# A change to a kernel

A Trainium2 kernel in Tile. Each change is traced through the code before it is run; then its result is given, and at the end why.

## The inputs

From the reference program:

~~~python
D_MODEL = 2048
BATCH = 1
SEQ = 512
DEPTH = 1
ATTN_WIDTH = D_MODEL // 2
HEAD_DIM_ATTN = 128
N_HEADS_ATTN = ATTN_WIDTH // HEAD_DIM_ATTN
DILATION_PATTERNS = ((128, 1), (512, 4), (2048, 16))
RET_WIDTH = D_MODEL // 2
N_HEADS_RET = 4
RET_V_DIM = RET_WIDTH // N_HEADS_RET
RET_QK_DIM = RET_V_DIM // 2
RET_CHUNK = 128
MIX_WIDTH = ATTN_WIDTH + RET_WIDTH
IN_SPLIT_SIZES = (ATTN_WIDTH, ATTN_WIDTH, ATTN_WIDTH, ATTN_WIDTH,
                  N_HEADS_RET * RET_QK_DIM, N_HEADS_RET * RET_QK_DIM, RET_WIDTH, RET_WIDTH)
IN_PROJ_WIDTH = sum(IN_SPLIT_SIZES)
IN_SPLIT_IDX = tuple(int(i) for i in np.cumsum(IN_SPLIT_SIZES)[:-1])
NORM_EPS = 1e-6
MASK_VALUE = -1e30
kernel_name = "hybrid_dilated_attn_retention_encoder"
_drawn_inputs = setup_inputs
def setup_inputs(seed: int = 0) -> dict:
    key = jax.random.key(seed)
    ks = jax.random.split(key, 10)
    f32 = jnp.float32
    x = jax.random.normal(ks[0], (BATCH, SEQ, D_MODEL), f32)
    c = jax.random.normal(ks[1], (BATCH, D_MODEL), f32)
    norm_gain = 1.0 + 0.02 * jax.random.normal(ks[2], (DEPTH, D_MODEL), f32)
    w_ada = 0.5 * D_MODEL ** -0.5 * jax.random.normal(ks[3], (DEPTH, D_MODEL, 3 * D_MODEL), f32)
    b_ada = 0.02 * jax.random.normal(ks[4], (DEPTH, 3 * D_MODEL), f32)
    w_in = D_MODEL ** -0.5 * jax.random.normal(ks[5], (DEPTH, D_MODEL, IN_PROJ_WIDTH), f32)
    w_out = MIX_WIDTH ** -0.5 * jax.random.normal(ks[6], (DEPTH, MIX_WIDTH, D_MODEL), f32)
    gamma = 1.0 - jnp.exp2(-5.0 - jnp.arange(N_HEADS_RET, dtype=f32))
    base_logit = jnp.log(gamma) - jnp.log1p(-gamma)
    ret_decay_logit_f = base_logit[None] + 0.1 * jax.random.normal(ks[7], (DEPTH, N_HEADS_RET), f32)
    ret_decay_logit_b = base_logit[None] + 0.1 * jax.random.normal(ks[8], (DEPTH, N_HEADS_RET), f32)
    final_gain = 1.0 + 0.02 * jax.random.normal(ks[9], (D_MODEL,), f32)
    return {"x": x, "c": c, "norm_gain": norm_gain, "w_ada": w_ada, "b_ada": b_ada,
            "w_in": w_in, "w_out": w_out, "ret_decay_logit_f": ret_decay_logit_f,
            "ret_decay_logit_b": ret_decay_logit_b, "final_gain": final_gain}
def setup_inputs(seed=0):
    import zlib
    import numpy as np
    out = dict(_drawn_inputs(seed))
    spreads = {}
    factors = {'norm_gain': 8.0, 'b_ada': 3.662, 'final_gain': 2.789}
    for name, (base, spread) in spreads.items():
        noise = np.random.default_rng([zlib.crc32(name.encode()), seed]).standard_normal(out[name].shape)
        drawn = base * np.exp(spread * noise) if base else spread * noise
        out[name] = __import__('jax').numpy.asarray(drawn.astype(out[name].dtype))
    for name, factor in factors.items():
        out[name] = (out[name] * factor).astype(out[name].dtype)
    return out
~~~

## The kernel

This version passes the check below. Parts that the changes do not touch are left out, as marked.

~~~python
import math
from contextlib import ExitStack
import concourse.bass as bass
import concourse.tile as tile
from concourse import mybir
from concourse.masks import make_identity
from concourse._compat import with_exitstack
F32 = mybir.dt.float32
F32R = mybir.dt.float32r
I32 = mybir.dt.int32
AF = mybir.ActivationFunctionType
ALU = mybir.AluOpType
AX = mybir.AxisListType
PSUM = bass.MemoryType.PSUM
P = 128
D = 2048
S = 512
NT = S // P
NK = D // P
HD = 128
N_HEADS_A = 8
RET_V = 256
EPS = 1e-6
SLOPES = [2.0 ** (-8.0 * (h + 1.0) / N_HEADS_A) for h in range(N_HEADS_A)]
SCALE = HD ** -0.5
MASK = -1e30
TW = 2 * S - P
OFF = S - P
OFF_QA, OFF_KA, OFF_VA, OFF_ZA = 0, 1024, 2048, 3072
OFF_QR, OFF_KR, OFF_VR, OFF_ZR = 4096, 4608, 5120, 6144
UC = 256
CHUNKS = [1, 2, 2, 3, 4, 4]
N_PERSIST = 2
MORE_AT, MORE = 2, 5
ADA_SPAN = 0.65
TAB_SPAN = 16
WARM = 4, 1, 1
FIRST_W = OFF_KA + UC
LAG = 3
RAW, RAW1, WB, LOOK, LEAD, LEAD0, LEAD1, EB, YB = 3, 3, 3, 2, 4, 2, 8, 1, 22
LINE = 16
GR = 2
GATE_RATE = 0.9
N_FIRST = 13
AR = 3
@with_exitstack
def trunk_kernel(ctx, tc, x, c, norm_gain, w_ada, b_ada, w_in, w_out, dec_f, dec_b, final_gain, out):
    nc = tc.nc
    x2, o2 = x[0], out[0]
    wi, wo, wa = w_in[0], w_out[0], w_ada[0]
    const = ctx.enter_context(tc.tile_pool(name="const", bufs=1))
    wp = ctx.enter_context(tc.tile_pool(name="wp", bufs=2))
    psP = ctx.enter_context(tc.tile_pool(name="psP", bufs=4, space=PSUM))
    psA = ctx.enter_context(tc.tile_pool(name="psA", bufs=3, space=PSUM))
    psM = ctx.enter_context(tc.tile_pool(name="psM", bufs=1, space=PSUM))
    small = ctx.enter_context(tc.tile_pool(name="small", bufs=8))
    def bank(pool, nm):
        return pool.tile([P, 512], F32, tag="b", name=nm)
    turn = [0]
    def bank4(nm):
        turn[0] += 1
        return bank(psA if turn[0] % 4 else psM, nm)
    def f32(ap):
        return ap.bitcast(F32)
    early = {"on": True, "n": 0, "lead": LEAD0}
    def raw_tile():
        early["n"] += 1
        if early["on"] and early["n"] % 2 == 0:
            return aap.tile([P, 1024], F32, tag="raw1", name="raw1", bufs=RAW1)
        return wp.tile([P, 1024], F32, tag="raw", name="raw", bufs=RAW)
    def rsqrt_mean(dst, ss, inv_n, n):
        ms = small.tile([P, 4], F32, tag="ms", name="ms")
        nc.vector.tensor_scalar(ms[:, :n], ss, inv_n, EPS, op0=ALU.mult, op1=ALU.add)
        nc.gpsimd.tensor_tensor(dst, ms[:, :n], mhalf[:, :n], op=ALU.pow)
    def mm3(o, lh, ll, rh, rl, start, stop, swap=False):
        nc.tensor.matmul(o, lh, rh, start=start, stop=False, skip_group_check=True)
        for a, b in ((ll, rh), (lh, rl)) if swap else ((lh, rl), (ll, rh)):
            nc.tensor.matmul(o, a, b, start=False, stop=stop and b is (rl if swap else rh), skip_group_check=True)
    hp_scope = ExitStack()
    hp = hp_scope.enter_context(tc.tile_pool(name="hp", bufs=1, side="right"))
    hh = [hp.tile([P, S], F32R, name=f"hh{k}") for k in range(NK)]
    groups = [range(sum(CHUNKS[:i]), sum(CHUNKS[: i + 1])) for i in range(len(CHUNKS))]
    xt_tiles = {i: hp.tile([P, len(g), S], F32, tag=f"g{i}", name=f"xT{i}") for i, g in enumerate(groups) if i}
    xT = {k: xt_tiles[i][:, k - groups[i][0], :] for i in xt_tiles for k in groups[i]}
    hl = [None] * NK
    xn_scope = ExitStack()
    aap = xn_scope.enter_context(tc.tile_pool(name="aap", bufs=2, side="right"))
    x3_scope = ExitStack()
    x3p = x3_scope.enter_context(tc.tile_pool(name="x3p", bufs=1, side="right"))
    x_scope = ExitStack()
    xp = x_scope.enter_context(tc.tile_pool(name="xp", bufs=1, side="right"))
    c_row = xp.tile([NK, P], F32, name="c_row")
    bg_row = xp.tile([48, P], F32, name="bg_row")
    raw0 = [xp.tile([P, NK, P], F32, name=f"raw0{b}") for b in range(2)]
    xn = [(x3p if t == 3 else xp).tile([P, D], F32, name=f"xt{t}") for t in range(NT)]
    def load0(q, b, i):
        q.dma_start(
            raw0[b][:, i * 8 : (i + 1) * 8],
            wa[i * 8 * P : (i + 1) * 8 * P, b * D : b * D + P].rearrange("(a p) f -> p a f", p=P),
        )
    nc.gpsimd.dma_start(c_row, c.rearrange("b (k p) -> (b k) p", p=P))
    for q, t, a, b in ((nc.scalar, 0, 0, 1024), (nc.sync, 0, 1024, D), (nc.scalar, 1, 0, D), (nc.scalar, 2, 0, D)):
        q.dma_start(xn[t][:, a:b], x2[t * P : (t + 1) * P, a:b])
    for i in range(2):
        for b in range(2):
            load0(nc.sync, b, i)
    nc.sync.dma_start(xn[3], x2[3 * P : S, :])
    raw_w = raw_tile()
    nc.sync.dma_start(raw_w[:, : 2 * UC], wi[0:P, FIRST_W : FIRST_W + 2 * UC])
    ssx = const.tile([P, NT, 2], F32, name="ssx")
    rsx = const.tile([P, NT], F32, name="rsx")
    ident = const.tile([P, P], F32, name="ident")
    make_identity(nc, ident)
    ones = const.tile([P, P], F32, name="ones")
    nc.gpsimd.memset(ones, 1.0)
    ones_r = const.tile([P, 1], F32R, name="ones_r")
    mhalf = const.tile([P, 4], F32, name="mhalf")
    nc.gpsimd.memset(mhalf, -0.5)
    mln2 = const.tile([P, 1], F32, name="mln2")
    nc.gpsimd.memset(mln2, -math.log(2.0))
    nc.gpsimd.dma_start(bg_row[0:32, :], b_ada[:, 0 : 2 * D].rearrange("b (k p) -> (b k) p", p=P))
    nc.gpsimd.dma_start(bg_row[32:48, :], norm_gain.rearrange("b (k p) -> (b k) p", p=P))
    ct = const.tile([P, NK], F32, name="ct")
    ce = const.tile([P, NK], F32, name="ce")
    av = const.tile([P, NK], F32, name="av")
    sv = const.tile([P, NK], F32, name="sv")
    md = const.tile([P, 2 * NK], F32, name="md")
    pin = tc.keep_in_program_order
    marks = {}
    def after(ins, ref):
        tc.add_manual_dep(
            ins.ins,
            ref.ins.name,
            mybir.DependencyInfo(mybir.DependencyClass.NoSync, mybir.DependencyReason.DATA),
            reason="after",
        )
    def conv(src, n, at, pin_low=None):
        both = wp.tile([P, 1024 + 128], F32R, tag="w", name="w", bufs=WB)
        hi, lo = both[:, at : at + 512], both[:, at + 512 : at + 1024]
        dh, dl = hi[:, :n], lo[:, :n]
        if len(src.shape) == 3:
            dh = dh.rearrange("p (k f) -> p k f", k=src.shape[1])
            dl = dl.rearrange("p (k f) -> p k f", k=src.shape[1])
        c1 = nc.scalar.copy(dh, src)
        if pin_low is not None:
            pin_low.append(lambda: pin(nc.vector.tensor_tensor(dl, src, f32(dh), op=ALU.subtract)))
            pin(c1)
            return hi, lo
        c2 = nc.vector.tensor_tensor(dl, src, f32(dh), op=ALU.subtract)
        marks["split"] = c2
        marks["conv"] = marks.get("conv", 0) + 1
        if marks["conv"] < 3:
            after(c1, marks["hh"])
            after(c2, marks["hl"])
        return hi, lo
    def make_h(k, nk, k_first):
        tmp = aap.tile([P, S], F32, tag="ht", name="ht", bufs=4)
        a, b = av[:, k : k + 1], sv[:, k : k + 1]
        ins = nc.scalar.activation(hh[k], xT[k], AF.Identity, scale=a, bias=b)
        if k_first == 1:
            marks["hh"] = ins
            nc.vector.tensor_scalar(tmp, xT[k], a, b, op0=ALU.mult, op1=ALU.add)
        else:
            nc.scalar.activation(tmp, xT[k], AF.Identity, scale=a, bias=b)
        tmps[k] = tmp
    def make_hl(k, nk, k_first):
        if k == k_first:
            i = [g[0] for g in groups].index(k)
            new = hp.tile([P, nk, S], F32R, tag=f"g{i}", name=f"hl{k}")
            for j in range(nk):
                hl[k + j] = new[:, j, :]
        nc.vector.tensor_tensor(hl[k], tmps[k], f32(hh[k]), op=ALU.subtract)
    tmps = {}
    def h_pieces(k0, nk):
        return [(lambda f=f, k=k: f(k, nk, k0)) for f in (make_h, make_hl) for k in range(k0, k0 + nk)]
    def ada_pieces(k0, nk):
        n = nk * P
        acc = aap.tile([P, 2, 4 * P], F32, tag="aacc", name="aacc")
        npc = 2048 // (2 * n)
        raws = {}
        def load(kr):
            raw = aap.tile([P, 2048], F32, tag="araw", name="araw", bufs=AR)
            rv = raw[:, : npc * 2 * n].rearrange("p (a b f) -> p a b f", a=npc, b=2)
            src = wa[kr * P : (kr + npc) * P, 0 : 2 * D].rearrange(
                "(a p) (b f) -> p a b f", p=P, b=2
            )[:, :, :, k0 * P : k0 * P + n]
            for b in range(2):
                nc.sync.dma_start(rv[:, :, b], src[:, :, b])
            raws[kr] = rv
        def add(kr):
            rv = raws[kr]
            for a in range(npc):
                if kr + a == 0:
                    first = nc.scalar.activation(acc[:, :, :n], rv[:, a], AF.Copy, scale=ct[:, 0:1])
                    if k0 in (1, 3):
                        after(first, marks["hh"])
                else:
                    ins = nc.vector.scalar_tensor_tensor(
                        acc[:, :, :n], rv[:, a], ct[:, kr + a : kr + a + 1], acc[:, :, :n],
                        op0=ALU.mult, op1=ALU.add,
                    )
                    if k0 in (1, 3) and kr + a == 1:
                        after(ins, marks["hl"])
        def sums():
            ks = slice(k0, k0 + nk)
            sl = slice(NK + k0, NK + k0 + nk)
            if k0 == 1:
                ps = bank(psM, "psm")
                for b in range(2):
                    for j in range(nk):
                        nc.tensor.matmul(
                            ps[:, b * nk + j : b * nk + j + 1], acc[:, b, j * P : (j + 1) * P], ones[:, 0:1],
                            start=b + j == 0, stop=b + j == nk, skip_group_check=True,
                        )
                nc.vector.tensor_tensor(sv[:, ks], ps[:, 0:nk], bg[:, ks], op=ALU.add)
                nc.vector.tensor_tensor(av[:, ks], ps[:, nk : 2 * nk], bg[:, sl], op=ALU.add)
                marks["hl"] = nc.vector.tensor_tensor(
                    av[:, ks], av[:, ks], bg[:, 32 + k0 : 32 + k0 + nk], op=ALU.mult
                )
                return
            for b in range(2):
                if b == 0 or nk > 2:
                    ps = bank(psM, "psm")
                    o = 0
                for j in range(nk):
                    cs = slice(o + j * P, o + (j + 1) * P)
                    nc.tensor.transpose(ps[:, cs], acc[:, b, j * P : (j + 1) * P], ident)
                for j in range(nk):
                    junk = aap.tile([P, P], F32, tag="junk", name="junk")
                    col = b * NK + k0 + j
                    cs = slice(o + j * P, o + (j + 1) * P)
                    nc.scalar.activation(junk, ps[:, cs], AF.Identity, accum_out=md[:, col : col + 1])
                o += nk * P
            nc.vector.tensor_tensor(sv[:, ks], md[:, ks], bg[:, ks], op=ALU.add)
            nc.vector.tensor_tensor(av[:, ks], md[:, sl], bg[:, sl], op=ALU.add)
            nc.vector.tensor_tensor(av[:, ks], av[:, ks], bg[:, 32 + k0 : 32 + k0 + nk], op=ALU.mult)
        krs = list(range(0, NK, npc))
        def step(i):
            if i >= AR:
                add(krs[i - AR])
            if i < len(krs):
                load(krs[i])
        return (
            [(lambda i=i: step(i)) for i in range(len(krs) + AR)]
            + [sums]
            + h_pieces(k0, nk)
        )
    bg = const.tile([P, 48], F32, name="bg")
    def turn_rows():
        pin(nc.tensor.transpose(ps0[:, 64:112], bg_row, ident[0:48, 0:48]))
    def rows():
        pin(nc.vector.tensor_copy(bg, ps0[:, 64:112]))
        pin(nc.vector.tensor_scalar_add(bg[:, 16:32], bg[:, 16:32], 1.0))
    def silu_c_pe():
        pin(nc.tensor.transpose(ps0[:, 0:NK], c_row, ident[0:NK, 0:NK]))
    def silu_c():
        pin(nc.scalar.activation(ce, ps0[:, 0:NK], AF.Exp, scale=-1.0))
        pin(nc.vector.tensor_scalar_add(ce, ce, 1.0))
        pin(nc.vector.reciprocal(ce, ce))
        pin(nc.vector.tensor_tensor(ct, ps0[:, 0:NK], ce, op=ALU.mult))
    psa = bank(psA, "psa")
    psk = bank(psA, "psk")
    ps0 = bank(psA, "ps0")
    psk3 = bank(psM, "psk3")
    row0 = xp.tile([1, 2 * P], F32, name="row0")
    def sums0(b, i):
        for a in range(8 * i, 8 * i + 8):
            pin(
                nc.tensor.matmul(
                    psa[0:1, b * P : (b + 1) * P], ct[:, a : a + 1], raw0[b][:, a, :],
                    start=a + b == 0, stop=a == NK - 1, skip_group_check=True,
                )
            )
    def sums0_turned():
        pin(nc.scalar.copy(row0, psa[0:1, 0 : 2 * P]))
        for b in range(2):
            pin(nc.tensor.transpose(psa[:, 256 + b : 257 + b], row0[:, b * P : (b + 1) * P], ident[0:1, 0:1]))
    def shift_scale0():
        pin(nc.vector.tensor_tensor(sv[:, 0:1], psa[:, 256:257], bg[:, 0:1], op=ALU.add))
        pin(nc.vector.tensor_tensor(av[:, 0:1], psa[:, 257:258], bg[:, NK : NK + 1], op=ALU.add))
        pin(nc.vector.tensor_tensor(av[:, 0:1], av[:, 0:1], bg[:, 32:33], op=ALU.mult))
    def squares_a(t):
        sa = xp.tile([P, 1024], F32, tag="sqa", name="sqa")
        marks["sq"] = pin(nc.scalar.activation(sa, xn[t][:, 0:1024], AF.Square, accum_out=ssx[:, t, 0:1]))
    def squares(t):
        sd = aap.tile([P, 1024], F32, tag="aacc", name="sqd")
        v = xn[t][:, 1024:2048]
        pin(nc.vector.tensor_tensor_reduce(sd, v, v, 1.0 / D, EPS, ALU.mult, ALU.add, ssx[:, t, 1:2]))
    def factor(t):
        ms = small.tile([P, 1], F32, tag="ms1", name="ms1", bufs=2)
        pin(
            nc.vector.scalar_tensor_tensor(
                ms, ssx[:, t, 0:1], 1.0 / D, ssx[:, t, 1:2], op0=ALU.mult, op1=ALU.add
            )
        )
        nc.gpsimd.tensor_tensor(rsx[:, t : t + 1], ms, mhalf[:, 0:1], op=ALU.pow)
    def scaled(t, a, b):
        v = xn[t][:, a:b]
        marks["sc"] = pin(nc.vector.tensor_scalar_mul(v, v, rsx[:, t : t + 1]))
    psx = {}
    def k0_part(t):
        o = psk3[:, 0:P] if t == 3 else psk[:, t * P : (t + 1) * P]
        pin(nc.tensor.transpose(o, xn[t][:, 0:P], ident))
    BANKS = (1, 5), (5, 8), (8, 12), (12, 16)
    def turned(t, b, late=False):
        ps = psx[t, b] = bank(psM if late else psP, "psx")
        for k in range(*BANKS[b]):
            j = k - BANKS[b][0]
            ins = nc.tensor.transpose(ps[:, j * P : (j + 1) * P], xn[t][:, k * P : (k + 1) * P], ident)
            if not late:
                pin(ins)
    def evacuated(t, b, eng, late=False):
        k0, k1 = BANKS[b]
        for i, g in enumerate(groups):
            lo, hi = max(g[0], k0), min(g[-1] + 1, k1)
            if i and lo < hi:
                dst = xt_tiles[i][:, lo - g[0] : hi - g[0], t * P : (t + 1) * P]
                src = psx[t, b][:, (lo - k0) * P : (hi - k0) * P].rearrange("p (k f) -> p k f", k=hi - lo)
                marks[eng] = eng(dst, src)
                if not late:
                    pin(marks[eng])
    act, dve = nc.scalar.copy, nc.vector.tensor_copy
    hl[0] = hp.tile([P, 1, S], F32R, tag="g0", name="hl0")[:, 0, :]
    tmp0 = aap.tile([P, S], F32, tag="ht", name="ht", bufs=4)
    def h0_high(cols, src):
        marks["hh"] = pin(nc.scalar.activation(hh[0][:, cols], src, AF.Identity, scale=av[:, 0:1], bias=sv[:, 0:1]))
    def h0_sum(cols, src):
        pin(nc.vector.tensor_scalar(tmp0[:, cols], src, av[:, 0:1], sv[:, 0:1], op0=ALU.mult, op1=ALU.add))
    def h0_low(cols):
        marks["hl"] = pin(nc.vector.tensor_tensor(hl[0][:, cols], tmp0[:, cols], f32(hh[0][:, cols]), op=ALU.subtract))
    def warm(n, ps):
        for _ in range(n):
            o = ps[:, 128:512].rearrange("p (a f) -> p a f", a=3)
            pin(nc.tensor.matmul(o, ones, ident.unsqueeze(1).to_broadcast([P, 3, P]), start=True, stop=True))
    A, B = slice(0, 3 * P), slice(3 * P, S)
    warm(WARM[0], psk3)
    squares_a(0)
    squares(0)
    factor(0)
    silu_c_pe()
    scaled(0, 0, P)
    scaled(0, P, 1024)
    silu_c()
    warm(WARM[1], psk3)
    k0_part(0)
    turned(0, 0)
    turned(0, 1)
    scaled(0, 1024, D)
    turned(0, 2)
    turned(0, 3)
    evacuated(0, 0, act)
    evacuated(0, 1, act)
    for t in (1, 2):
        squares_a(t)
        squares(t)
        factor(t)
    warm(WARM[2], psk3)
    turn_rows()
    sums0(0, 0)
    evacuated(0, 2, act)
    evacuated(0, 3, act)
    for t in (1, 2):
        scaled(t, 0, P)
        scaled(t, P, 1024)
        k0_part(t)
        turned(t, 0)
        turned(t, 1)
        evacuated(t, 0, act)
        evacuated(t, 1, act)
        sums0(t % 2, t // 2)
    sums0(1, 1)
    scaled(1, 1024, D)
    scaled(2, 1024, D)
    rows()
    squares_a(3)
    squares(3)
    factor(3)
    turned(1, 2)
    sums0_turned()
    pinned = []
    first_w = conv(raw_w[:, : 2 * UC], 2 * UC, LINE, pinned)
    shift_scale0()
# ... lines 383 to 398 left out
    def last_rows(b):
        if b == 1:
            v = xn[3][:, 1024:D]
            after(nc.vector.tensor_scalar_mul(v, v, rsx[:, 3:4]), marks["sc"])
        turned(3, b, True)
        evacuated(3, b, dve if b else act, True)
    late = [lambda b=b: last_rows(b) for b in range(4)]
    x_scope.close()
    dlt = const.tile([P, TW], F32, name="dlt")
    lcn = const.tile([P, TW], F32, name="lcn")
    lg = const.tile([P, 8], F32, name="lg")
    nlg = const.tile([P, 8], F32, name="nlg")
    def table_pieces(scratch):
        V = nc.vector
# ... lines 413 to 415 left out
        def p0():
            nc.gpsimd.iota(ti, pattern=[[1, TW]], base=-OFF, channel_multiplier=-1)
            V.tensor_copy(dlt, ti)
            nc.scalar.activation(lcn, dlt, AF.Abs)
        def p1():
            V.tensor_single_scalar(t2, lcn, 256.0, op=ALU.is_le)
            V.tensor_single_scalar(lcn, lcn, 64.0, op=ALU.is_le)
        def p2():
            V.tensor_single_scalar(ti, ti, 15, op=ALU.bitwise_and)
            V.scalar_tensor_tensor(lcn, ti, 0.0, lcn, op0=ALU.is_equal, op1=ALU.add)
        def p3():
            V.tensor_single_scalar(ti, ti, 3, op=ALU.bitwise_and)
            V.scalar_tensor_tensor(t2, ti, 0.0, t2, op0=ALU.is_equal, op1=ALU.mult)
        def p4():
            V.tensor_tensor(lcn, lcn, t2, op=ALU.add)
            V.tensor_scalar(t2, lcn, 2.0, math.log(2.0), op0=ALU.is_equal, op1=ALU.mult)
        def p5():
            V.tensor_scalar(tf, lcn, 3.0, math.log(3.0), op0=ALU.is_equal, op1=ALU.mult)
            V.tensor_tensor(t2, t2, tf, op=ALU.add)
        def p6():
            V.tensor_scalar(tf, lcn, 0.0, MASK, op0=ALU.is_equal, op1=ALU.mult)
            V.tensor_tensor(lcn, t2, tf, op=ALU.add)
        def p7():
# ... lines 439 to 441 left out
            e8 = small.tile([P, 8], F32, tag="e8", name="e8", bufs=1)
            z8 = small.tile([P, 8], F32, tag="z8", name="z8", bufs=1)
            q8 = small.tile([P, 8], F32, tag="q8", name="q8", bufs=1)
# ... lines 445 to 459 left out
    gap = ctx.enter_context(tc.tile_pool(name="gap", bufs=1))
    gap.tile([P, 24], F32, name="gap")
    yp = ctx.enter_context(tc.tile_pool(name="yp", bufs=YB))
    ytiles = [None] * NK
    def y_new(k):
        ytiles[k] = yp.tile([P, S], F32, tag="y", name=f"y{k}")
        return ytiles[k]
# ... lines 467 to 469 left out
    place = {"T": LINE, "N": 0}
    def shared_conv(ats, c0s, k0, nk):
        m = len(c0s)
        lo_c = min(c0s)
        st = {}
        def ld():
            if k0 == 0 and lo_c == FIRST_W:
                assert m == 2
            elif "raw" not in st:
                raw = raw_tile()
                rv = raw[:, : nk * m * UC].rearrange("p (k f) -> p k f", k=nk)
                nc.sync.dma_start(
                    rv,
                    wi[k0 * P : (k0 + nk) * P, lo_c : lo_c + m * UC].rearrange("(k p) f -> p k f", p=P),
                )
                st["raw"] = rv
        def cv(j):
            off = (c0s[j] - lo_c) // UC
            if nk == 1:
                if k0 == 0 and lo_c == FIRST_W:
                    st[0] = first_w
                if off // 2 not in st:
                    a, b = off // 2 * 512, min(off // 2 * 512 + 512, m * UC)
                    st[off // 2] = conv(st["raw"][:, 0, a:b], b - a, ats[j])
                w = st[off // 2]
                o = off % 2 * UC
                return w[0][:, o : o + UC], w[1][:, o : o + UC]
            return conv(st["raw"][:, :, off * UC : (off + 1) * UC], nk * UC, ats[j])
        return [(ld, lambda j=j: cv(j)) for j in range(m)]
    def run_queue():
        while queue:
            f = queue.pop(0)
            if f is None:
                return
            f()
# ... lines 505 to 520 left out
    def flush_one():
        item, wt = pending.pop(0)
        item["mm"](wt)
        if not hold_queue:
            run_queue()
    def flush():
        while loaded or pending:
            feed(None)
    def unit_items(mode, c0, k0, nk, pss, start, stop, post, cvf=None, leave=False):
        items = []
        hold = {}
        ks = list(range(k0, k0 + nk))
        for a in range(0, nk, 2):
            kk = ks[a : a + 2]
            def ld(a=a):
                m = min(4, nk - a)
                raw = raw_tile()
                nc.sync.dma_start(
                    raw[:, : m * UC].rearrange("p (k f) -> p k f", k=m),
                    wi[(k0 + a) * P : (k0 + a + m) * P, c0 : c0 + UC].rearrange(
                        "(k p) f -> p k f", p=P
                    ),
                )
                hold["raw", a] = raw
            def cv(a=a, kk=kk):
                raw = hold["raw", a // 4 * 4]
                at = 0 if leave and a + 2 >= nk else place[mode]
                return conv(raw[:, (a % 4) * UC : (a % 4 + len(kk)) * UC], len(kk) * UC, at)
            def mm(wt, kk=kk, last=(a + 2 >= nk)):
# ... lines 550 to 554 left out
                if mode == "T":
                    for ft in range(2):
                        fs = slice(ft * P, (ft + 1) * P)
                        for j, k in enumerate(kk):
                            mm3(
                                ps[ft], wh[:, j, fs], wl[:, j, fs], hh[k], hl[k],
                                start and k == k0, stop and k == k0 + nk - 1, k == 0,
                            )
                else:
                    for t in range(NT):
                        o = ps[t // 2][:, (t % 2) * UC : (t % 2 + 1) * UC]
                        ts = slice(t * P, (t + 1) * P)
                        for j, k in enumerate(kk):
                            mm3(
                                o, hh[k][:, ts], hl[k][:, ts], wh[:, j, :], wl[:, j, :],
                                start and k == k0 and t % 2 == 0, stop and k == k0 + nk - 1,
                            )
                if last:
# ... lines 573 to 576 left out
    cur = {}
    def split(hi, lo, src, scale=1.0):
        nc.scalar.activation(hi, src, AF.Copy, scale=scale)
        if scale == 1.0:
            nc.vector.tensor_tensor(lo, src, f32(hi), op=ALU.subtract)
        else:
            nc.vector.scalar_tensor_tensor(lo, src, scale, f32(hi), op0=ALU.mult, op1=ALU.subtract)
    def ev_split(key, scale, g):
        def ev(srcs):
            for i in range(2):
                h = pools["w"].tile([P, 512], F32R, tag=f"{key}h{i}", name=f"{key}h{i}", bufs=1)
                l = pools["w"].tile([P, 512], F32R, tag=f"{key}l{i}", name=f"{key}l{i}", bufs=1)
                split(h, l, srcs[i], scale)
                cur[f"{key}h{i}", g], cur[f"{key}l{i}", g] = h, l
        return ev
    spare = {}
    def ev_v(g, alt=False):
        def ev(srcs):
            if alt:
                if "v" not in spare:
                    spare["v"] = [yp.tile([P, 512], F32R, tag="y", name=f"vx{i}") for i in range(4)]
                h, l = spare["v"][:2], spare["v"][2:]
            else:
                h = [pools["w"].tile([P, 512], F32R, tag=f"vh{i}", name=f"vh{i}", bufs=1) for i in range(2)]
                l = [pools["w"].tile([P, 512], F32R, tag=f"vl{i}", name=f"vl{i}", bufs=1) for i in range(2)]
            for i in range(2):
                split(h[i], l[i], srcs[i])
            cur["vh", g], cur["vl", g] = h, l
        return ev
    def vpart(v, j, es=slice(0, UC)):
        return v[j // 2][:, j % 2 * UC : (j % 2 + 1) * UC][:, es]
    def ev_z(g, alt=False):
        def ev(srcs):
            if alt and "g" not in spare:
                spare["g"] = [yp.tile([P, 512], F32, tag="y", name=f"gx{i}") for i in range(2)]
            for i in range(2):
                if alt:
                    s = spare["g"][i]
                else:
                    s = pools["w"].tile([P, 512], F32, tag=f"g{i}", name=f"g{i}", bufs=1)
                e = pools["w"].tile([P, 512], F32, tag="e", name="e", bufs=EB)
# ... lines 618 to 624 left out
    def pair_units(g):
        return {
            "q": ("T", OFF_QA + g * UC, ev_split("q", SCALE, g)),
            "k": ("T", OFF_KA + g * UC, ev_split("k", 1.0, g)),
            "v": ("N", OFF_VA + g * UC, ev_v(g)),
            "z": ("T", OFF_ZA + g * UC, ev_z(g)),
        }
    def attention(hd, i2):
        st = {}
        def begin():
            for n in ("qh", "ql", "kh", "kl", "g"):
                st[n] = cur[f"{n}{i2}", hd // 2]
            st["vh"], st["vl"] = cur["vh", hd // 2], cur["vl", hd // 2]
            wk = pools["w"]
            ad = wk.tile([P, TW], F32, tag="tab", name="ad", bufs=1)
            nc.scalar.activation(ad, dlt, AF.Abs, scale=SLOPES[hd])
            nc.vector.tensor_tensor(ad, lcn, ad, op=ALU.subtract)
            st["ad"] = ad
            st["pth"] = wk.tile([P, NT, S], F32R, tag="pth", name="pth", bufs=1)
            st["ptl"] = wk.tile([P, NT, S], F32R, tag="ptl", name="ptl", bufs=1)
        def scores(tiles):
            wk = pools["w"]
            pts = []
            for i in tiles:
# ... lines 649 to 651 left out
                pt = wk.tile([P, S], F32, tag="p", name="pt", bufs=2)
                nm = small.tile([P, 1], F32, tag="nm", name="nm")
                den = small.tile([P, 1], F32, tag="den", name="den")
# ... lines 655 to 663 left out
        def trans():
            for i, (pt, den) in st["p"]:
                qs = slice(i * P, (i + 1) * P)
                tp_ = bank4("tp")
                for j in range(NT):
                    nc.tensor.transpose(tp_[:, j * P : (j + 1) * P], pt[:, j * P : (j + 1) * P], ident)
                tv = tp_.rearrange("p (j t) -> p j t", j=NT)
                nc.scalar.copy(st["pth"][:, :, qs], tv)
                nc.vector.tensor_tensor(
                    st["ptl"][:, :, qs], tv, f32(st["pth"][:, :, qs]), op=ALU.subtract
                )
        def pv():
            op = bank4("op")
            es = slice(i2 * P, (i2 + 1) * P)
            for j in range(NT):
                mm3(
                    op, vpart(st["vh"], j, es), vpart(st["vl"], j, es),
                    st["pth"][:, j, :], st["ptl"][:, j, :], j == 0, j == NT - 1,
                )
            nc.vector.tensor_tensor(y_new(hd), op, st["g"], op=ALU.mult)
        return [
            begin, lambda: scores((0, 1)), None, None, trans, lambda: scores((2, 3)), None, None,
            trans, None, None, pv, None,
        ]
    def retention(r, i2):
        st = {}
        def begin():
# ... lines 691 to 694 left out
            dt = wk.tile([P, TW], F32, tag="tab", name="dt", bufs=1)
# ... lines 696 to 702 left out
            st["pth"] = wk.tile([P, NT, S], F32R, tag="pth", name="pth", bufs=1)
            st["ptl"] = wk.tile([P, NT, S], F32R, tag="ptl", name="ptl", bufs=1)
            st["ss"] = small.tile([P, 4], F32, tag="ss", name="ss")
            st["ops"] = []
        def scores(tiles):
            wk = pools["w"]
            for j in tiles:
                js = slice(j * P, (j + 1) * P)
                sp = bank4("sp")
                mm3(sp, st["kh"][:, js], st["kl"][:, js], st["qh"], st["ql"], True, True)
                pt = wk.tile([P, S], F32, tag="p", name="pt", bufs=2)
                nc.vector.tensor_tensor(pt, sp, st["dt"][:, OFF - P * j : OFF - P * j + S], op=ALU.mult)
                nc.scalar.copy(st["pth"][:, j, :], pt)
                nc.vector.tensor_tensor(st["ptl"][:, j, :], pt, f32(st["pth"][:, j, :]), op=ALU.subtract)
        def pv(b):
# ... lines 718 to 727 left out
            for i in (2 * b, 2 * b + 1):
                o = op[:, (i % 2) * RET_V : (i % 2 + 1) * RET_V]
                sc = pools["w"].tile([P, RET_V], F32, tag="yn", name="sc", bufs=2)
                nc.scalar.activation(sc, o, AF.Square, accum_out=st["ss"][:, i : i + 1])
            if b == 1:
                st["rs"] = small.tile([P, 4], F32, tag="rs", name="rs")
                rsqrt_mean(st["rs"], st["ss"], 1.0 / RET_V, 4)
        def fin():
            tps = [bank4("tp") for _ in range(2)]
            for i in range(NT):
                o = st["ops"][i // 2][:, (i % 2) * RET_V : (i % 2 + 1) * RET_V]
                gsrc = cur[f"g{i // 2}", 20 + r][:, (i % 2) * RET_V : (i % 2 + 1) * RET_V]
                yn = pools["w"].tile([P, RET_V], F32, tag="yn", name="yn", bufs=2)
                nc.vector.scalar_tensor_tensor(
                    yn, o, st["rs"][:, i : i + 1], gsrc, op0=ALU.mult, op1=ALU.mult
                )
                for f in range(2):
                    nc.tensor.transpose(
                        tps[f][:, i * P : (i + 1) * P], yn[:, f * P : (f + 1) * P], ident
                    )
            for f in range(2):
                y = y_new(8 + 2 * r + f)
                if f:
                    nc.scalar.copy(y, tps[f])
                else:
                    nc.vector.tensor_copy(y, tps[f])
        first = [
            begin, lambda: scores((0, 1)), None, lambda: scores((2, 3)), None, None,
            lambda: pv(0), None, lambda: pv(1), None,
        ]
        return first, [fin, None]
    def heads(g):
        return attention(2 * g, 0) + attention(2 * g + 1, 1)
    pu = [pair_units(g) for g in range(4)]
    ph1 = [pu[g][n] for g in range(4) for n in "qkvz"][:N_FIRST]
    NU = len(ph1)
    persist = [[bank(psP, "pp") for _ in range(2)] for u in range(N_PERSIST)]
    accs = {}
    apart = []
    begun = set()
    keep_now = {}
    GROUPS = [[0], [1]] + [list(range(i, NU, 4)) for i in (2, 3, 4, 5)]
    ORDER = [u for g in GROUPS for u in g]
    for u in range(N_PERSIST, NU):
        accs[u] = [yp.tile([P, 512], F32, tag="y", name=f"acc{u}_{i}") for i in range(2)]
    wk_scope = ExitStack()
    k0 = 0
    agenda = {}
    fed = 0
    for i, f in enumerate(late):
        agenda.setdefault(LEAD1 + LOOK + i, []).append(f)
    def plan(fs, start, span):
        for i, f in enumerate(fs):
            agenda.setdefault(start + (i * span) // len(fs), []).append(f)
    def open_more():
        x3_scope.close()
        pools["more"] = xn_scope.enter_context(tc.tile_pool(name="more", bufs=1, side="right"))
    agenda.setdefault(LEAD1 + LOOK + len(late), []).append(open_more)
    more = {}
    def add_more(u, i):
        nc.vector.tensor_tensor(accs[u][i], accs[u][i], more[u, i], op=ALU.add)
    def open_wk():
        xn_scope.close()
        pools["w"] = wk_scope.enter_context(tc.tile_pool(name="wk", bufs=1))
        pools["dec"] = pools["w"].tile([P, 104], F32, name="dec")[:, 0:8]
        tabs = pools["w"].tile([P, NT * S], F32, tag="pth", name="tabs", bufs=1)
        plan(table_pieces(tabs), fed + 1, TAB_SPAN)
    def feed_next(item):
        nonlocal fed
        feed(item)
        fed += 1
        for f in agenda.pop(fed - 1, ()):
            f()
    for ci, nk in enumerate(CHUNKS):
        lastc = ci == len(CHUNKS) - 1
        early["on"] = ci < len(CHUNKS) - 2
        items = []
        order = ORDER
        if (len(CHUNKS) - 1 - ci) % 2:
            order = order[::-1]
        if lastc:
            order = list(range(NU))
        leaving = {u for u, v in zip(order, order[1:]) if ph1[u][0] == "T" and ph1[v][0] == "N"}
        cvs = {}
        if nk <= 2:
            for g in GROUPS:
                per = 4 // nk
                for i in range(0, len(g), per):
                    part = g[i : i + per]
                    for u, f in zip(part, shared_conv(
                        [0 if u in leaving else place[ph1[u][0]] for u in part], [ph1[u][1] for u in part], k0, nk
                    )):
                        cvs[u] = f
        loose = [u for u in order if u >= N_PERSIST]
        kept, keep_now = keep_now, {} if lastc else {loose[-1]: None}
        if ci == MORE_AT:
            apart = [(u, i) for u in loose[1:-1:3] for i in range(2)][:MORE]
        if ci == MORE_AT + 2:
            plan([(lambda u=u, i=i: add_more(u, i)) for u, i in apart], fed + 1, 12)
        for u in order:
            mode, c0, ev = ph1[u]
            def post(ps, u=u, ev=ev, lastc=lastc, keep_now=keep_now, away=apart if ci == MORE_AT else ()):
                if u in keep_now:
                    keep_now[u] = ps
                    return
                if u >= N_PERSIST:
                    for i in range(2):
                        if (u, i) in away:
                            more[u, i] = pools["more"].tile([P, 512], F32, name=f"more{u}_{i}")
                            nc.scalar.copy(more[u, i], ps[i])
                        elif u not in begun:
                            nc.scalar.copy(accs[u][i], ps[i])
                        else:
                            nc.vector.tensor_tensor(accs[u][i], accs[u][i], ps[i], op=ALU.add)
                    begun.add(u)
                if lastc:
                    src = accs[u] if u >= N_PERSIST else ps
                    if u < 4:
                        ev(src)
                    else:
                        queue.append(lambda: ev(src))
                    if u % 4 == 3:
                        queue.extend(heads(u // 4))
            if u < N_PERSIST:
                pss = lambda u=u: persist[u]
                start, stop = ci == 0, lastc
            elif u in kept:
                pss = lambda u=u, kept=kept: kept[u]
                start, stop = False, u not in keep_now
            else:
                pss = lambda: [bank(psA, "pw") for _ in range(2)]
                start, stop = True, u not in keep_now
            items += unit_items(mode, c0, k0, nk, pss, start, stop, post, cvs.get(u), u in leaving)
        if not lastc:
            n2 = CHUNKS[ci + 1]
            nxt = []
            for i in range(0, n2, 4):
                nxt += ada_pieces(k0 + nk + i, min(4, n2 - i))
            before_last = ci == len(CHUNKS) - 2
            span = int(len(items) * ADA_SPAN) if before_last else len(items)
            plan(nxt, fed + LAG, span)
            if before_last:
                agenda.setdefault(fed + LAG + span, []).append(open_wk)
        if ci == 0:
            for it in items:
                it["load"]()
        else:
            early["lead"] = LEAD1
        for it in items:
            feed_next(it)
        k0 += nk
    def gate_pieces(h):
        st = {}
        gs = slice(2 * D + h * 512, 2 * D + (h + 1) * 512)
        def load(kr):
            raws[h * NK + kr] = pools["w"].tile([P, 512], F32, tag="graw", name="graw", bufs=GR)
            nc.sync.dma_start(raws[h * NK + kr], wa[kr * P : (kr + 1) * P, gs])
        def add(kr):
            raw = raws[h * NK + kr]
            if kr == 0:
                st["acc"] = pools["w"].tile([P, 512], F32, tag="gacc", name="gacc", bufs=1)
                ins = nc.vector.tensor_scalar_mul(st["acc"], raw, ct[:, 0:1])
            else:
                ins = nc.vector.scalar_tensor_tensor(
                    st["acc"], raw, ct[:, kr : kr + 1], st["acc"], op0=ALU.mult, op1=ALU.add
                )
            after(ins, marks["split"])
        def parts():
            st["parts"] = conv(st["acc"], 512, LINE)
        def total():
            row = pools["w"].tile([1, 512], F32, tag="grow", name="grow", bufs=1)
            nc.sync.dma_start(row, b_ada[0:1, gs])
            ps = bank4("psg")[0:1, :]
            for i in range(2):
                nc.tensor.matmul(ps, ones_r, st["parts"][i], start=i == 0, stop=i == 1)
            nc.vector.tensor_tensor(row, row, ps, op=ALU.add)
            nc.sync.dma_start(grow_d[0:1, h * 512 : (h + 1) * 512], row)
        return load, add, parts, total
    dramp = ctx.enter_context(tc.tile_pool(name="dramp", bufs=1, space=bass.MemoryType.DRAM))
    grow_d = dramp.tile([1, D], F32, name="grow_d")
# ... lines 908 to 912 left out
        def step(n=n):
            if n >= GR:
                gp[(n - GR) // NK][1]((n - GR) % NK)
            if n < 4 * NK:
                gp[n // NK][0](n % NK)
# ... lines 918 to 922 left out
    def some_gate(due):
        gcount[0] += 1
        while gate and (due is None or gcount[0] * GATE_RATE >= n_gate - len(gate)):
            f = gate.pop(0)
            if f is not None:
                f()
            if due is not None:
                break
    held = []
    def whole(mode, c0, post, leave):
        def pss():
            while len(held) > 1:
                f = queue.pop(0)
                if f is not None:
                    f()
            held.append(c0)
            return [bank(psP, "pp") for _ in range(2)]
        for it in unit_items(mode, c0, 0, NK, pss, True, True, post, leave=leave):
            feed_next(it)
            if c0 >= OFF_QR:
                some_gate(True)
    def run_unit(unit, after=(), leave=False):
        mode, c0, ev = unit
        def post(ps):
            def evac():
                ev(ps)
                held.pop(0)
            queue.append(evac)
            queue.extend(after)
        whole(mode, c0, post, leave)
    rest = [pu[g][n] for g in range(4) for n in "qkvz"][N_FIRST:]
# ... lines 954 to 978 left out
            def ld(kk=kk):
                raw = raw_tile()
                nc.sync.dma_start(
                    raw.rearrange("p (k f) -> p k f", k=per),
                    wo[kk[0] * P : (kk[0] + per) * P, c0 : c0 + n].rearrange("(k p) f -> p k f", p=P),
                )
                hold["raw", kk[0]] = raw
            def cv(kk=kk):
                raw = hold["raw", kk[0] // per * per]
                return conv(raw[:, (kk[0] % per) * n : (kk[0] % per) * n + 512], 512, LINE if n == 512 or kk[0] == 0 else 0)
# ... lines 989 to 1005 left out
    def post_g(dg, outs):
        for t in range(NT):
            queue.extend([lambda t=t: finish(t, dg * 512, 512, outs[t], dg), None])
    def ysplit(k):
        nc.scalar.copy(yh[k], ytiles[k])
        nc.vector.tensor_tensor(yl[k], ytiles[k], f32(yh[k]), op=ALU.subtract)
    some_gate(None)
    g0 = out_items(0, 512, lambda: [(bank(psP, "po"), True) for _ in range(NT)], lambda o: post_g(0, o))
    nf = LEAD + LOOK
    for n, it in enumerate(g0[:nf]):
# ... lines 1016 to 1021 left out
    opA = ctx.enter_context(tc.tile_pool(name="opA", bufs=1, side="right"))
    for k in range(NK):
        hi = opA.tile([P, S], F32R, name=f"yh{k}")
        lo = opA.tile([P, S], F32R, name=f"yl{k}")
# ... lines 1026 to 1031 left out
    def first(wt):
        mm_first(wt)
        yh[0], yl[0] = y0
# ... lines 1035 to 1048 left out
    opB = ctx.enter_context(tc.tile_pool(name="opB", bufs=1))
    res = []
    for t in range(NT):
        res.append(opB.tile([P, D], F32, name=f"res{t}"))
    fbc = opB.tile([P, D], F32, name="fbc")
    gbc = opB.tile([P, D], F32, name="gbc")
    ssf = opB.tile([P, NT, 5], F32, name="ssf")
    sst = opB.tile([P, NT], F32, name="sst")
    rsf = opB.tile([P, NT], F32, name="rsf")
    def gate_row(s):
        nc.sync.dma_start(gbc[:, s], grow_d[0:1, s].to_broadcast([P, s.stop - s.start]))
    def columns(g):
        cs = slice(g * 512, (g + 1) * 512)
        gs = slice(g * 512, 1792 if g == 3 else (g + 1) * 512)
        fg = final_gain.rearrange("(a d) -> a d", a=1)
        return (
            [lambda: gate_row(gs)]
            + [lambda t=t: nc.sync.dma_start(res[t][:, cs], x2[t * P : (t + 1) * P, cs]) for t in range(NT)]
            + [lambda: nc.sync.dma_start(fbc[:, cs], fg[0:1, cs].to_broadcast([P, 512]))]
        )
    def finish(t, c0, n, ps, slot):
        cs = slice(c0, c0 + n)
        tmp = opB.tile([P, 512], F32, tag="otmp", name="otmp", bufs=2)
        if slot < 4:
            nc.vector.tensor_tensor(tmp[:, :n], ps, gbc[:, cs], op=ALU.mult)
            ps = tmp[:, :n]
        nc.vector.tensor_tensor(res[t][:, cs], res[t][:, cs], ps, op=ALU.add)
        ss = ssf[:, t, slot : slot + 1]
        if slot < 4:
            nc.scalar.activation(tmp[:, :n], res[t][:, cs], AF.Square, accum_out=ss)
        else:
            nc.vector.tensor_tensor_reduce(
                tmp[:, :n], res[t][:, cs], res[t][:, cs], 1.0, 0.0, ALU.mult, ALU.add, ss
            )
        if slot == 3:
            nc.vector.reduce_sum(sst[:, t : t + 1], ssf[:, t, 0:4], axis=AX.X)
            nc.vector.tensor_scalar(sst[:, t : t + 1], sst[:, t : t + 1], 1.0 / D, EPS, op0=ALU.mult, op1=ALU.add)
        if slot == 4:
            ms = small.tile([P, 4], F32, tag="ms", name="ms")
# ... lines 1088 to 1092 left out
    def store(t):
        cuts = (0, 256, 640, 1024, 1408, 1728, D)
        for i in range(6):
            v = res[t][:, cuts[i] : cuts[i + 1]]
            if i in (1, 4):
                nc.scalar.activation(v, v, AF.Copy, scale=rsf[:, t : t + 1])
            else:
                nc.vector.tensor_scalar_mul(v, v, rsf[:, t : t + 1])
            (nc.scalar if i == 4 else nc.sync).dma_start(o2[t * P : (t + 1) * P, cuts[i] : cuts[i + 1]], v)
    def run_items(items, side):
        done = 0
        for n, it in enumerate(items):
            feed(it)
            upto = min(len(side), (len(side) * (n + 1) + len(items) - 1) // len(items))
            for f in side[done:upto]:
                f()
            done = upto
    side = [lambda k=k: ysplit(k) for k in [*range(ny, NK), 0]] + columns(0)
    def last_load(k, i):
        if i == 0:
# ... lines 1113 to 1118 left out
        raw = hold_ll["raw"]
        hi = yp.tile([P, 512], F32R, tag="y", name="lhi")
        lo = yp.tile([P, 512], F32R, tag="y", name="llo")
# ... lines 1122 to 1129 left out
    hold_ll = {}
    ll = [lambda k=k, i=i: last_load(k, i) for k in range(0, NK, 4) for i in range(2)]
    sides = [side, columns(1) + columns(2) + [lambda: gate_row(slice(1792, D))], ll[:5] + columns(3), ll[5:]]
    run_items(g0[nf:], sides[0])
    for dg in (1, 2):
        own = (lambda nm: bank(psP, nm)) if dg == 2 else bank4
        run_items(
            out_items(
                dg * 512, 512, lambda own=own: [(own("po"), True) for _ in range(NT)],
                lambda o, dg=dg: post_g(dg, o),
            ),
            sides[dg],
        )
    def halves():
        b = [bank4("po") for _ in range(2)]
        return [(b[t // 2][:, (t % 2) * 256 : (t % 2 + 1) * 256], t % 2 == 0) for t in range(NT)]
    def post3(outs):
        for t in range(NT):
            queue.extend([lambda t=t: finish(t, 1536, 256, outs[t], 3), None])
    run_items(out_items(1536, 256, halves, post3), sides[3])
    flush()
# ... lines 1151 to 1160 left out
_INS = ["x", "c", "norm_gain", "w_ada", "b_ada", "w_in", "w_out",
        "ret_decay_logit_f", "ret_decay_logit_b", "final_gain"]
def kernel(**inputs):
# ... lines 1164 to 1170 left out
    for name in _INS:
        a = _np.ascontiguousarray(inputs[name])
        arrays[f"in_{name}_dram"] = a
        args.append(nc.dram_tensor(f"in_{name}_dram", a.shape, _mybir.dt.from_np(a.dtype), kind="ExternalInput").ap())
    args.append(nc.dram_tensor("out_0_dram", (1, S, D), F32, kind="ExternalOutput").ap())
# ... lines 1176 to 1180 left out
~~~

## The check

Each version is built for the chip and then run in the instruction-level simulator with its race detector on. The run must end, and the outputs must be finite and agree with the reference within bounds. A version can fail by a data race, a semaphore race, a deadlock, NaN or inf, wrong values, a read of memory that it has not written, or a refusal by the build. The simulator fills memory that was never written with NaN and refuses most reads of bytes that still belong to an earlier tile. Tile gives a tile its slot at its first write; tiles of one tag take their slots in the order in which the code first writes them, while other ready work may be reordered; a deadlock over slots is found when the kernel is built.

## Change 1, to the kernel above

~~~diff
--- before.py
+++ after.py
@@ -31,7 +31,7 @@
 UC = 256
 CHUNKS = [1, 2, 2, 3, 4, 4]
 N_PERSIST = 2
-MORE_AT, MORE = 2, 5
+MORE_AT, MORE = 2, 7
 ADA_SPAN = 0.65
 TAB_SPAN = 16
 WARM = 4, 1, 1
@@ -154,7 +154,7 @@
             after(c2, marks["hl"])
         return hi, lo
     def make_h(k, nk, k_first):
-        tmp = aap.tile([P, S], F32, tag="ht", name="ht", bufs=4)
+        tmp = aap.tile([P, S], F32, tag="ht", name="ht", bufs=2)
         a, b = av[:, k : k + 1], sv[:, k : k + 1]
         ins = nc.scalar.activation(hh[k], xT[k], AF.Identity, scale=a, bias=b)
         if k_first == 1:
@@ -172,7 +172,8 @@
         nc.vector.tensor_tensor(hl[k], tmps[k], f32(hh[k]), op=ALU.subtract)
     tmps = {}
     def h_pieces(k0, nk):
-        return [(lambda f=f, k=k: f(k, nk, k0)) for f in (make_h, make_hl) for k in range(k0, k0 + nk)]
+        order = [(f, k0 + j - d) for j in range(nk + 1) for f, d in ((make_h, 0), (make_hl, 1)) if 0 <= j - d < nk]
+        return [(lambda f=f, k=k: f(k, nk, k0)) for f, k in order]
     def ada_pieces(k0, nk):
         n = nk * P
         acc = aap.tile([P, 2, 4 * P], F32, tag="aacc", name="aacc")
@@ -321,7 +322,7 @@
                     pin(marks[eng])
     act, dve = nc.scalar.copy, nc.vector.tensor_copy
     hl[0] = hp.tile([P, 1, S], F32R, tag="g0", name="hl0")[:, 0, :]
-    tmp0 = aap.tile([P, S], F32, tag="ht", name="ht", bufs=4)
+    tmp0 = aap.tile([P, S], F32, tag="ht", name="ht", bufs=2)
     def h0_high(cols, src):
         marks["hh"] = pin(nc.scalar.activation(hh[0][:, cols], src, AF.Identity, scale=av[:, 0:1], bias=sv[:, 0:1]))
     def h0_sum(cols, src):
@@ -785,7 +786,7 @@
     agenda.setdefault(LEAD1 + LOOK + len(late), []).append(open_more)
     more = {}
     def add_more(u, i):
-        nc.vector.tensor_tensor(accs[u][i], accs[u][i], more[u, i], op=ALU.add)
+        after(nc.vector.tensor_tensor(accs[u][i], accs[u][i], more[u, i], op=ALU.add), marks["split"])
     def open_wk():
         xn_scope.close()
         pools["w"] = wk_scope.enter_context(tc.tile_pool(name="wk", bufs=1))
@@ -821,9 +822,9 @@
         loose = [u for u in order if u >= N_PERSIST]
         kept, keep_now = keep_now, {} if lastc else {loose[-1]: None}
         if ci == MORE_AT:
-            apart = [(u, i) for u in loose[1:-1:3] for i in range(2)][:MORE]
+            apart = [(u, 0) for u in loose[1 : 1 + MORE]]
         if ci == MORE_AT + 2:
-            plan([(lambda u=u, i=i: add_more(u, i)) for u, i in apart], fed + 1, 12)
+            plan([(lambda u=u, i=i: add_more(u, i)) for u, i in apart], fed + 1, 4 * MORE)
         for u in order:
             mode, c0, ev = ph1[u]
             def post(ps, u=u, ev=ev, lastc=lastc, keep_now=keep_now, away=apart if ci == MORE_AT else ()):
~~~

### Trace

1. The diff, hunk by hunk.
- `MORE` goes from 5 to 7: more `more{u}_{i}` tiles of [P, 512] F32 in pool `more`.
- `make_h`: tag `ht` of pool `aap` goes from 4 slots to 2.
- `h_pieces`: `make_h` and `make_hl` are interleaved instead of all highs first. This touches tags `ht` and `g{i}`.
- `tmp0`: the same `ht` tag, bufs=2.
- `add_more`: gains `after(..., marks["split"])`, a NoSync edge.
- `apart`: now `(u, 0)` for seven consecutive units.
- The plan of the `add_more` calls spans `4 * MORE` = 28 items instead of 12.

2. Space. Tag `ht` gives back 2 x 2048 = 4096 bytes a partition. `more` grows from 5 x 2048 = 10240 to 7 x 2048 = 14336, also 4096. Both lie on the right side, and `more` opens after `x3_scope.close()` while `aap` is still open. The sum on that side is unchanged, so no new space refusal is shown.

3. The new piece order. `order` runs j from 0 to nk, with (make_h, 0) before (make_hl, 1).
- nk=1: h(k0), hl(k0).
- nk=2: h(k0), h(k0+1), hl(k0), hl(k0+1). This equals the old order.
- nk=3: h(k0), h(k0+1), hl(k0), h(k0+2), hl(k0+1), hl(k0+2).
- nk=4: h0, h1, hl0, h2, hl1, h3, hl2, hl3.
Each k gets one high and one low, and each `tmps[k]` is set before `make_hl` reads it. The index set is complete.

4. Do two `ht` slots suffice by their own counts? With nk=3 the third `tmp` is first written in h(k0+2). Slot 0 is then held by tmp(k0), whose last reader is `nc.vector.tensor_tensor(hl[k], tmps[k], f32(hh[k]), ...)` in hl(k0), which comes earlier in program order. On the `ht` tag alone this closes: at most two are live. `tmp0` has its last reader in `h0_low`, which belongs to the pinned opening, so it hands its slot on too.

5. That count assumes hl(k0) can run before h(k0+2). What does hl(k0) write? At `k == k_first` it makes `new = hp.tile([P, nk, S], F32R, tag=f"g{i}", ...)`. Pool `hp` has bufs=1, and the same tag holds `xt_tiles[i] = hp.tile([P, len(g), S], F32, tag=f"g{i}", ...)`. So `new` takes its one slot from xT{i}, and gets it only when every accessor of xT{i} has finished. The accessors include `nc.scalar.activation(hh[k], xT[k], ...)` and `nc.scalar.activation(tmp, xT[k], ...)` for every k of the group, since `xT[k]` is a slice of that one tile.

6. The group with nk=3: i=3, k0=5, k in 5, 6, 7, planned during ci=2 by `nxt += ada_pieces(k0 + nk + i, min(4, n2 - i))` with n2=3.
- h(5): writes hh[5] and tmp(5), in `ht` slot a.
- h(6): writes hh[6] and tmp(6), in slot b.
- hl(5): first write of `new` in g3, which needs xT3 released, so it needs both reads of xT[7] in h(7).
- h(7): its second activation writes tmp(7), a third `ht` tile. It needs slot a, so it needs hl(5), the reader of tmp(5).
So hl(5) waits for h(7), and h(7) waits for hl(5).

7. Could tmp(6) free its slot instead? Its reader hl(6) writes `hl[6] = new[:, 1, :]`, the same unplaced tile g3, so it is behind the same release. Could reordering help? The cycle consists of slot and data conditions, not queue order: tmp(7) has no other free `ht` slot, and g3 has one slot. Neither can be first in any order.

8. Is the hh write of h(7) enough to release xT3? No. The branch for `k_first` not 1 has a second read of xT[7], the activation into `tmp`, and that one is blocked. If instead g3 were handed over early, that read would find another tile's bytes, but the stated slot rule makes the first write wait.

9. Did the old code avoid this? There h(5), h(6), h(7) came first with 4 slots: three `tmp` tiles fit, xT3 was fully read, then hl(5) took g3. With nk=4 exactly four fit, which accounts for the constant 4. With two slots, any group of three or more deadlocks; the groups of four at i=4 and i=5 have the same cycle. The groups of two are fine: two `tmp` tiles fit and both highs precede hl(k0).

10. `apart`. At ci=2, (6-1-2) % 2 = 1, so the order is reversed: 9, 5, 12, 8, 4, 11, 7, 3, 10, 6, 2, 1, 0. `loose` is 9, 5, 12, 8, 4, 11, 7, 3, 10, 6, 2, and `loose[1:8]` is 5, 12, 8, 4, 11, 7, 3. Unit 2 is in `keep_now` and is excluded; unit 9 is kept from ci=1 and is excluded as well. Half 0 goes to `more`, half 1 is added to `accs` directly, as `(u, i) in away` is tested per half. The arithmetic is sound as long as every `add_more` lands before the last chunk's evacuation.

11. The plan of `add_more` at ci=4, with fed = F. Offsets `(i*28)//7` are 0, 4, ..., 24, so the entries are F+1, F+5, F+9, F+13, F+17, F+21, F+25. A chunk of nk=4 has 2 items per unit, 26 in all, so the last entry falls on its last item. However, `span = int(26 * 0.65)` = 16, and `open_wk` is put at `fed + LAG + span` = F+19. It runs `xn_scope.close()`, which closes `more`. The adds at F+21 and F+25 therefore read `more` tiles after their pool has closed. The old entries ended at F+1+9 = F+10, before F+19. This is a second hazard; whether the builder rejects the late access at once or only defers the release is not shown by the printed lines.

12. `after(..., marks["split"])`: the split is a vector instruction issued earlier in the trace, and the add is a vector instruction too. The edge points backward to an already traced instruction, so it makes no cycle by itself. All operands of the add are in SBUF, so it is legal for VectorE.

13. Lines in `feed` and `unit_items` are left out; the cycle of step 6 does not depend on them.

14. Weighing. The cycle between tag `ht` (2 slots) and tag `g3` (1 slot) holds on every schedule and arises at the group of three, before ci=4 is reached in execution. The `more` tiles used after closing come second and depend on how the builder treats a closed pool. Forecast: a deadlock over slots, found when the kernel is built.

Verdict before the run: it deadlocks (chance of passing: 3 in 100).

### Result

The version deadlocked.

~~~text
DeadlockException: Deadlock detected!
Tile hl5_1133 (needed by I-1134, InstTensorTensor from kernel.py::172) is waiting for a slot of tag 'g3' of pool 'hp' (bufs=1); all of that tag's slots are held by xT3_94.
Tile ht_1135 (needed by I-1137, InstActivation from kernel.py::164) is waiting for a slot of tag 'ht' (without tag= or offset=, a tile's tag is its name) of pool 'aap' (bufs=2); all of that tag's slots are held by ht_1082, ht_1107.
Tile w_1395 (needed by I-1396, InstTensorCopy from kernel.py::144) is waiting for a slot of tag 'w' (without tag= or offset=, a tile's tag is its name) of pool 'wp' (bufs=3); all of that tag's slots are held by w_1333, w_1353, w_1375.
Tile raw1_1437 (needed by I-1438, InstDMACopy from kernel.py::539) is waiting for a slot of tag 'raw1' (without tag= or offset=, a tile's tag is its name) of pool 'aap' (bufs=3); all of that tag's slots are held by raw1_1159, raw1_1264, raw1_1373.
Tile raw_1485 (needed by I-1486, InstDMACopy from kernel.py::539) is waiting for a slot of tag 'raw' (without tag= or offset=, a tile's tag is its name) of pool 'wp' (bufs=3); all of that tag's slots are held by raw_1205, raw_1331, raw_1404.
If the tiles on a line above must be live at the same time, raise bufs= for their tag or give some of them another tag.
  line 1177, in kernel: with _tile.TileContext(nc) as tc:
~~~

## Trying a fix

Step 6 found it: hl5_1133 needs g3 from xT3_94, while ht_1135 needs a slot held by ht_1082 or ht_1107. Sums beyond two need other room: the spent acc offers two halves, costing no space. Step 11's adds after open_wk are mended too.

~~~diff
--- before.py
+++ after.py
@@ -155,5 +155,6 @@
         return hi, lo
     def make_h(k, nk, k_first):
-        tmp = aap.tile([P, S], F32, tag="ht", name="ht", bufs=2)
+        j = k - k_first
+        tmp = room[k_first][:, j - 2, :] if j > 1 else aap.tile([P, S], F32, tag="ht", name="ht", bufs=2)
         a, b = av[:, k : k + 1], sv[:, k : k + 1]
         ins = nc.scalar.activation(hh[k], xT[k], AF.Identity, scale=a, bias=b)
@@ -172,4 +173,5 @@
         nc.vector.tensor_tensor(hl[k], tmps[k], f32(hh[k]), op=ALU.subtract)
     tmps = {}
+    room = {}
     def h_pieces(k0, nk):
         order = [(f, k0 + j - d) for j in range(nk + 1) for f, d in ((make_h, 0), (make_hl, 1)) if 0 <= j - d < nk]
@@ -178,4 +180,5 @@
         n = nk * P
         acc = aap.tile([P, 2, 4 * P], F32, tag="aacc", name="aacc")
+        room[k0] = acc
         npc = 2048 // (2 * n)
         raws = {}
@@ -825,5 +828,5 @@
             apart = [(u, 0) for u in loose[1 : 1 + MORE]]
         if ci == MORE_AT + 2:
-            plan([(lambda u=u, i=i: add_more(u, i)) for u, i in apart], fed + 1, 4 * MORE)
+            plan([(lambda u=u, i=i: add_more(u, i)) for u, i in apart], fed + 1, 2 * MORE)
         for u in order:
             mode, c0, ev = ph1[u]
~~~

Groups of three and four put their third and fourth sums in acc, after its transposes have read it, so every read of xT can finish before hl takes the slot. No bytes are added. The last add_more moves from F+25 to F+13, before open_wk at F+19. The remaining risks are the longer hold on aacc, the interleaved trace order and the already tight space for seven more tiles. Chance of passing: 87 in 100.

The patched version passed the check.

The run confirms that the patched version passes, though not on a chip. Room in `acc` cures the cycle; `ht` stays at two slots and `MORE` at 7. In groups of three and four, `acc` is held until the lows that use it have read it. The shorter span for the `add_more` calls was not tested alone, so it is not proven that the late adds needed mending.

## Why change 1 failed

The deciding rule is the stated slot rule, borne out by the message: a first write waits until the accessors of the slot's earlier holder are finished. Four `ht` slots protected these lines before, since the widest group is four: each high could run, and read its part of xT, before any low took the `g{i}` slot.

On a chip. The build stops while the instructions are being ordered, so no program exists and nothing reaches a chip.

The trace in hindsight. The forecast was right. Step 6 decided it: "So hl(5) waits for h(7), and h(7) waits for hl(5)."

Steps 5, 6 and 10 hold when recounted, and so do the numbers of step 11: 26 items, span 16, `open_wk` at F+19 and adds up to F+25.

Step 11 left open whether adds after `xn_scope.close()` are refused. The first run's message comes from the `with` line of `TileContext`, on whose exit the ordering is done, so the adds were not refused as they were traced. Whether they would pass the ordering and the check is not shown: that run stopped at the deadlock, and the patched version has no such adds. Step 9's same cycle for the groups of four was not run separately. Nothing decisive rested on left-out lines.

To carry over. When a change lowers a tag's `bufs`, whether or not it also reorders producers and consumers, check whether the consumer that frees a slot itself first writes a tile whose slot is held until the later producers have read it; counting live tiles of one tag alone misses such a cycle.
